# A change to a kernel

A Trainium2 kernel in raw Bass. Each change is traced through the code before it is run; then its result is given, and at the end why.

## The inputs

From the reference program:

~~~python
D_MODEL = 1024
BATCH = 1
SEQ = 512
DEPTH = 2
GRID_W = 64
CTX_LEN = 256
MLA_HEADS = 8
MLA_NOPE = 64
MLA_ROPE = 32
MLA_V = 64
MLA_QK = MLA_NOPE + MLA_ROPE
MLA_WIDTH = MLA_HEADS * MLA_V
Q_RANK = 256
KV_RANK = 128
SC_WIDTH = 256
SC_K = 3
CF_WIDTH = 256
CF_K = 31
D_MIX = MLA_WIDTH + SC_WIDTH + CF_WIDTH
IN_SPLITS = (Q_RANK, KV_RANK, MLA_ROPE, MLA_WIDTH, SC_WIDTH, SC_WIDTH, SC_WIDTH, SC_WIDTH, 2 * CF_WIDTH, CF_WIDTH)
D_IN = Q_RANK + KV_RANK + MLA_ROPE + MLA_WIDTH + 4 * SC_WIDTH + 3 * CF_WIDTH
ROPE_THETA = 10000.0
Q_BLOCK = 128
EPS = 1e-6
LN_EPS = 1e-5
DEPTH_2 = 1
HEAD_DIM = 64
N_HEADS_DIL = 8
N_HEADS_FOX = 8
D_DIL = N_HEADS_DIL * HEAD_DIM
D_FOX = N_HEADS_FOX * HEAD_DIM
D_MIX_2 = D_DIL + D_FOX
D_IN_2 = 3 * D_DIL + 3 * D_FOX + N_HEADS_FOX
DILATED_BRANCHES = ((128, 1), (512, 4), (2048, 16))
SEG = 128
BLOCK_Q = 128
N_BUCKETS = 32
MAX_DISTANCE = 2048
N_GROUPS = 4
EXPERTS_PER_GROUP = 8
N_EXPERTS = N_GROUPS * EXPERTS_PER_GROUP
D_EXPERT = 256
def setup_inputs(seed=0):
    out = dict(first_inputs(seed))
    for name, value in second_inputs(seed + 1).items():
        if name != "x":
            out[name + "_2"] = value
    return out
def setup_inputs(seed=0):
    import zlib
    import numpy as np
    out = dict(_drawn_inputs(seed))
    spreads = {}
    factors = {'q_norm_w': 8.0,
     'kv_norm_w': 5.466,
     'q_head_norm_w': 8.0,
     'k_head_norm_w': 8.0,
     'cf_conv_b': 3.1,
     'cf_ln_w': 4.962,
     'cf_ln_b': 4.354,
     'cf_pw_b': 3.43,
     'out_norm_dil_2': 4.054,
     'out_norm_fox_2': 3.52,
     'ffn_norm_2': 3.076,
     'b_router_group_2': 8.0,
     'b_router_expert_2': 8.0,
     'final_norm_2': 2.739}
    for name, (base, spread) in spreads.items():
        noise = np.random.default_rng([zlib.crc32(name.encode()), seed]).standard_normal(out[name].shape)
        drawn = base * np.exp(spread * noise) if base else spread * noise
        out[name] = __import__('jax').numpy.asarray(drawn.astype(out[name].dtype))
    for name, factor in factors.items():
        out[name] = (out[name] * factor).astype(out[name].dtype)
    return out
~~~

## The kernel

This version passes the check below. Parts that the changes do not touch are left out, as marked.

~~~python
from contextlib import ExitStack
import numpy as np
import concourse.bass as bass
from concourse import mybir
F32 = mybir.dt.float32
F32R = mybir.dt.float32r
I32 = mybir.dt.int32
U32 = mybir.dt.uint32
ACT = mybir.ActivationFunctionType
ALU = mybir.AluOpType
AX = mybir.AxisListType
NX = 512
NC = 256
NT = NX + NC
D = 1024
KT = 8
HEADS = 8
QK = 96
# ... lines 19 to 29 left out
SMALL = {}
def _small_columns():
    at = 0
# ... lines 33 to 39 left out
class Queue:
    def __init__(self, sem):
        self.sem, self.count, self.ops = sem, 0, []
    def __call__(self, make, *after, signal=True):
        self.ops.append((_tokens(after), make, (self.sem, 1) if signal else None))
# ... lines 45 to 48 left out
    def dma(self, out, src, slot, *after):
        slot.count += 16
        self.ops.append((_tokens(after), lambda e: e.dma_start(out, src), (slot.sem, 16)))
        return (slot.sem, slot.count)
    def last(self):
        return (self.sem, self.count)
# ... lines 55 to 57 left out
    def run(self, e, ops, seen):
        for op in ops:
            if op[0] == "register":
                _, name, ap, after, top = op
# ... lines 62 to 64 left out
            if op[0] == "guard":
                _, test, body, raised = op
# ... lines 67 to 73 left out
            after, make, signal = op
# ... lines 75 to 79 left out
            if signal:
                ins.then_inc(*signal)
# ... lines 82 to 87 left out
class Buf:
    def __init__(self, ap, slot=None):
        self.ap, self.free, self.slot, self.was = ap, [], slot, None
class Ring:
    def __init__(self, bufs):
        self.bufs = list(bufs)
    def take(self):
        b = self.bufs.pop(0)
        assert b.free is not None, "taken before its last readers are known"
        b.was, b.free = b.free, None
        self.bufs.append(b)
        return b
    def hold(self):
        b = self.take()
        self.bufs.remove(b)
        return b
    def release(self, b):
        self.bufs.append(b)
# ... lines 106 to 115 left out
def plan(items, base, end):
# ... lines 117 to 119 left out
    for _ in range(20000):
        placed = []
        for name, size, a, b in sorted(items, key=lambda x: weight[x[0]]):
            size = (size + 31) // 32 * 32
            spans = sorted((o, o + s) for _, o, s, p, q in placed if not (q < a or b < p))
            at = base
            for lo, hi in spans:
                if at + size <= lo:
                    break
                at = max(at, hi)
# ... lines 130 to 138 left out
def setup(nc, ctx, dram):
    K = Ctx()
    K.nc, K.d = nc, dram
    sem = lambda name: ctx.enter_context(nc.semaphore(name))
    K.pe, K.act, K.dve, K.pool, K.sp = (Queue(sem(n)) for n in ("s_pe", "s_act", "s_dve", "s_pool", "s_sp"))
    K.slot = lambda name: Slot(sem(name))
    kb = 1024
    row = NT * 4
    items = [
        ("ident", 512, 0, 199), ("ones", 512, 0, 199), ("ctab", 512, 0, 99), ("stab", 512, 0, 99),
        ("small", 4 * SMALL["n"], 0, 99), ("c2T", 1024, 0, 75), ("nhalf", 64, 0, 199),
        ("mod", 4 * 8 * 2 * 4, 0, 99), ("rope_w", 4 * 128, 0, 99), ("rope_t", 4 * 512, 0, 99),
        ("whead", 32, 0, 99), ("stat", 4 * 256, 0, 199),
        ("raw", 2 * 4 * kb, 0, 130), ("whi", 2 * 4 * kb, 0, 113), ("wlo", 2 * 4 * kb, 0, 113),
        ("xc", 8 * row, 0, 0), ("wmod0", 64 * kb, 0, 0), ("wmod1", 64 * kb, 40, 49),
        ("wgate0", 16 * kb, 10, 10), ("wgate1", 16 * kb, 60, 60), ("modrow", 2 * kb, 0, 75),
        ("tmpa", 5 * 3264, 0, 25), ("tmpc", 5 * 3264, 40, 75),
        ("tmpe", 5 * 3264, 90, 100),
        ("x1", 8 * 512 * 4, 40, 100), ("xc1", 8 * 256 * 4, 40, 50), ("xr", 3 * row, 40, 40),
    ]
    for l, a in ((0, 0), (1, 50)):
        nt = 6 if l == 0 else 4
        r = row if l == 0 else 512 * 4
        items += [
            (f"hh{l}", 8 * row, a, a + 20), (f"hl{l}", 8 * row, a, a + 20),
            (f"cqw{l}", 3 * row, a + 10, a + 25), (f"krT{l}", row, a + 10, a + 10), (f"krN{l}", 6 * 32 * 4, a + 10, a + 25),
            (f"wkr{l}", 1024, a + 10, a + 10), (f"wkrh{l}", 1024, a + 10, a + 10), (f"wkrl{l}", 1024, a + 10, a + 10),
            (f"wuq{l}", 6 * kb, a + 10, a + 25), (f"wukv{l}", 4 * kb, a + 10, a + 25), (f"pw{l}", 2 * kb, a + 10, a + 25),
            (f"glu{l}", 2 * 828 * 4, a + 10, a + 25), (f"z{l}", 2 * 798 * 4, a + 10, a + 25),
            (f"scp{l}", 2 * 772 * 4, a + 10, a + 20), (f"scz{l}", 772 * 4, a + 10, a + 20),
            (f"qN{l}", nt * 768 * 4, a + 25, a + 30), (f"kN{l}", 6 * 768 * 4, a + 25, a + 30),
            (f"vN{l}", 6 * 512 * 4, a + 25, a + 30),
            (f"ybh{l}", 4 * r, a + 10, a + 40), (f"ybl{l}", 4 * r, a + 10, a + 40),
# ... lines 172 to 179 stand in the diff
        ("wf", 256, 100, 110), ("wfh", 256, 100, 110), ("wfl", 256, 100, 110),
        ("tmpf", 4 * 2 * kb, 110, 130), ("fC", 2 * kb, 110, 120), ("self", 4 * kb, 110, 110), ("sel", 4 * kb, 110, 120),
        ("vdil", 8 * kb, 110, 113), ("vfox", 8 * kb, 110, 120), ("q2", 16 * kb, 110, 120), ("k2", 8 * kb, 110, 120),
        ("tab", 3 * 2 * kb, 110, 113), ("lnn", 2 * kb, 110, 113), ("tri", 2 * kb, 110, 120),
        ("P2", 4 * 2 * kb, 110, 120), ("PT2", 16 * kb, 110, 120),
        ("y2h", 16 * kb, 110, 130), ("y2l", 16 * kb, 110, 130),
        ("wo2d", 32 * kb, 114, 130), ("wo2f", 32 * kb, 114, 130),
        ("row1", 4 * kb, 130, 139), ("row2", 4 * kb, 150, 199), ("kept", 4 * (3 * (GROUPS + MORE) + 24), 131, 199), ("ctl", 64, 131, 199), ("h2N", 16 * kb, 131, 139), ("h2T", 16 * kb, 131, 139),
        ("wr", 8 * 36 * 4, 131, 139), ("rt", 12 * kb, 131, 139), ("rc", 4 * kb, 131, 139),
        ("xg", 4 * 4 * kb, 140, 149), ("xg2_", 2 * 4 * kb, 140, 149), ("XT", 2 * 4 * kb, 140, 149), ("XT2_", 4 * kb, 140, 149),
        ("he", 4 * kb, 140, 149), ("Y", 3 * 4 * kb, 140, 149), ("Y2_", 2 * 4 * kb, 140, 149),
        ("yin", 4 * 8 * kb, 150, 199),
    ] + [(f"we{i}", 24 * kb, 130 if i < 2 else 131, 149) for i in range(5)]
    base = 16512
    K.at = plan(items, base, 229344)
    def sb(name, shape, dt=F32, where=None, skip=0):
        return nc.alloc_sbuf_tensor_at(name, shape, dt, offset=K.at[where or name] + skip)
    K.sb = sb
    return K
class Weights:
    def __init__(self, K, srcs):
        self.K, self.srcs, self.done = K, srcs, []
        self.raw = [Buf(K.sb(f"raw{i}", [128, 1024], F32, "raw", 4096 * i), K.slot(f"s_raw{i}")) for i in range(2)]
        self.hi = [Buf(K.sb(f"whi{i}", [128, 1024], F32R, "whi", 4096 * i)) for i in range(2)]
        self.lo = [Buf(K.sb(f"wlo{i}", [128, 1024], F32R, "wlo", 4096 * i)) for i in range(2)]
# ... lines 205 to 212 left out
    def split(self):
        K, i = self.K, len(self.done)
        if i >= len(self.srcs):
            return
        raw, hi, lo = self.raw[i % 2], *self.place.get(i, (self.hi[i % 2], self.lo[i % 2]))
        t_hi = K.act(lambda e: e.activation(hi.ap[:, :], raw.ap[:, :], ACT.Copy), self.loaded[i], hi.free)
        t_lo = K.pool(lambda e: e.tensor_tensor(lo.ap[:, :], raw.ap[:, :], hi.ap[:, :].bitcast(F32), ALU.subtract),
                      self.loaded[i], t_hi, lo.free)
        raw.free = [t_hi, t_lo]
# ... lines 222 to 227 left out
class Pair:
    def __init__(self, hi, lo, t_hi, t_lo):
        self.hi, self.lo, self.t_hi, self.t_lo = hi, lo, t_hi, t_lo
def mm3(K, dst, ws, xs, m=128):
    tok = None
    n = len(ws)
    for k in range(n):
        w, x = ws[k], xs[k]
        for a, b, need, p in ((w.hi, x.hi, (w.t_hi, x.t_hi), 0), (w.hi, x.lo, (x.t_lo,), 1), (w.lo, x.hi, (w.t_lo,), 2)):
            for j, (o, c, cols) in enumerate(dst):
                start, stop = k == 0 and p == 0, k == n - 1 and p == 2
                tok = K.pe(lambda e, o=o, a=a, b=b, c=c, cols=cols, start=start, stop=stop:
                           e.matmul(o, a, b[:, c:c + cols], start=start, stop=stop),
                           *need, signal=stop and j == len(dst) - 1)
    return tok
def tile_pairs(w, m=128):
    hi, lo, t_hi, t_lo = w
    return [Pair(hi.ap[:, 128 * k:128 * k + m], lo.ap[:, 128 * k:128 * k + m], t_hi, t_lo) for k in range(KT)]
def begin(K):
    nc, d = K.nc, K.d
    pe, act, dve, pool, sp = K.pe, K.act, K.dve, K.pool, K.sp
    sb = K.sb
    K.ident = sb("ident", [128, 128])
    K.ones = sb("ones", [128, 128])
    K.ctab = sb("ctab", [128, 4, 32])
    K.stab = sb("stab", [128, 4, 32])
    K.small = sb("small", [128, SMALL["n"]])
    K.c2T = sb("c2T", [128, KT, 32])
    K.nhalf = sb("nhalf", [128, 16])
    K.mod = sb("mod", [128, 4, KT, 2])
    K.rope_w = sb("rope_w", [128, 4, 32])
    K.rope_t = sb("rope_t", [128, 4, 4, 32])
    K.stat = sb("stat", [128, 256])
    K.modrow = sb("modrow", [128, 512])
    K.t_small = sp.dma(K.small[:, :], d["small"], K.slot("s_small"))
    K.t_ident = sp.dma(K.ident[:, :], d["ident"], K.slot("s_ident"))
    K.t_tab = [sp.dma(K.ctab[:, :, :], d["ctab"], K.slot("s_ctab")), sp.dma(K.stab[:, :, :], d["stab"], K.slot("s_stab"))]
    K.t_ones = dve(lambda e: e.memset(K.ones[:, :], 1.0))
    K.t_nhalf = dve(lambda e: e.memset(K.nhalf[:, :], -0.5))
    t = dve(lambda e: e.memset(K.c2T[:, :, :], 0.0))
# ... lines 268 to 274 stand in the diff
    at = SMALL[name] + n * l + i
    return K.small[:, at:at + cols]
def mod_shift_scale(K, l, wm, t_wm):
    pe, act, dve = K.pe, K.act, K.dve
    s = K.ps.take()
    for k in range(KT):
        for j in range(4):
            tok = pe(lambda e, k=k, j=j: e.matmul(s.ap[32 * j:32 * j + 32, 0:512], K.c2T[:, k, :], wm[:, k, 512 * j:512 * j + 512],
                                                  start=k == 0, stop=k == KT - 1, skip_group_check=True),
                     K.t_c2, t_wm[k], s.was if k == 0 else None, signal=k == KT - 1 and j == 3)
    K.t_wm_read = tok
    t = act(lambda e: e.activation(K.modrow[:, :], s.ap[:, 0:512], ACT.Copy), tok, K.t_mod_read)
    s.free = [t]
    s2 = K.ps.take()
    for q in range(4):
        tok = pe(lambda e, q=q: e.transpose(s2.ap[:, 128 * q:128 * q + 128], K.modrow[:, 128 * q:128 * q + 128], K.ident[:, :]),
                 t, K.t_ident, s2.was if q == 0 else None, signal=q == 3)
    K.t_mod_read = [tok]
    view = s2.ap[:, 0:512].rearrange("p (t j r) -> p t j r", t=4, j=4)
    out = []
    for j in range(4):
        b = small(K, "b_mod", l, 24, 8 * (j // 2) + 4 * (j % 2), 4).unsqueeze(2).to_broadcast([128, 4, 2])
        dst = K.mod[:, 0 if j < 2 else 3, 4 * (j % 2):4 * (j % 2) + 4, :]
        out.append(dve(lambda e, dst=dst, j=j, b=b: e.tensor_tensor(dst, view[:, :, j, 0:2], b, ALU.add), tok, K.t_small))
    s2.free = [out[-1]]
    nw = small(K, "norm_w", l, 8, 0, 8).unsqueeze(2).to_broadcast([128, KT, 2])
    t = dve(lambda e: e.tensor_scalar(K.mod[:, 3, :, :], K.mod[:, 3, :, :], 1.0, None, ALU.add), out[-1])
    K.t_mod = [dve(lambda e: e.tensor_tensor(K.mod[:, 1, :, :], K.mod[:, 3, :, :], nw, ALU.mult), t)]
def mod_gate(K, l):
# ... lines 304 to 306 left out
    toks = []
# ... lines 308 to 317 left out
        g.free = [tok]
    t = act(lambda e: e.activation(K.modrow[:, :], s.ap[:, 0:512], ACT.Copy), tok, K.t_mod_read)
    s.free = [t]
    s2 = K.ps.take()
    for q in range(4):
        tok = pe(lambda e, q=q: e.transpose(s2.ap[:, 128 * q:128 * q + 128], K.modrow[:, 128 * q:128 * q + 128], K.ident[:, :]),
                 t, s2.was if q == 0 else None, signal=q == 3)
    K.t_mod_read = [tok]
    view = s2.ap[:, 0:512].rearrange("p (t j r) -> p t j r", t=4, j=4)
    for c in range(2):
        b = small(K, "b_mod", l, 24, 16 + 4 * c, 4).unsqueeze(2).to_broadcast([128, 4, 2])
        dst = K.mod[:, 2, 4 * c:4 * c + 4, :]
        t = dve(lambda e, dst=dst, c=c, b=b: e.tensor_tensor(dst, view[:, :, c, 0:2], b, ALU.add), tok, K.t_gate_read)
        t = dve(lambda e, dst=dst, c=c: e.tensor_tensor(dst, view[:, :, 2 + c, 0:2], dst, ALU.add), t)
    s2.free = [t]
    K.t_gate = t
class Norm:
    def __init__(self, K, nt, d=D, eps=EPS, nk=KT, ring=None):
        self.K, self.nt, self.d, self.eps, self.nk, self.k = K, nt, d, eps, nk, 0
        self.ring = ring or K.ps
        self.s = self.ring.hold()
    def add(self, sq, tok):
        K, k = self.K, self.k
# ... lines 341 to 347 left out
        K, n = self.K, self.nt
        t = K.dve(lambda e: e.tensor_scalar(ms, self.s.ap[:, 0:n], 1.0 / self.d, self.eps, ALU.mult, ALU.add), self.tok, *after)
        self.s.free = [t]
# ... lines 351 to 357 left out
        tok = K.pe(lambda e, g=g, i=i: e.matmul(s.ap[:, 128 * i:128 * i + 128], K.ones[:, :], g.ap, start=True, stop=True),
                   t, s.was if i == 0 else None)
        g.free = [tok]
    return s, tok
def modulate(K, l, xs, t_xs, segs, rb, t_rb, hh, hl, tmps, after):
    out = []
    n = segs[-1][0] + segs[-1][1]
    for k in range(KT):
# ... lines 366 to 373 left out
        for c, m, v in segs:
            t_lo = K.dve(lambda e, b=b, k=k, c=c, m=m, v=v: e.scalar_tensor_tensor(
                hl[:, k, c:c + m], b.ap[:, c:c + m], K.mod[:, 0, k, v:v + 1], hh[:, k, c:c + m].bitcast(F32), ALU.add, ALU.subtract),
                t_hi, after)
        b.free = [t_hi, t_lo]
# ... lines 379 to 382 left out
def tmp_ring(K, name, n, width=816):
    return Ring([Buf(K.sb(f"{name}_{i}", [128, width], F32, name, 4 * width * i)) for i in range(n)])
def first_layer_block(K, l, hT, wt, w0, tmps, bg):
    pe, act, dve, pool, sp, d = K.pe, K.act, K.dve, K.pool, K.sp, K.d
    both = l == 0
    n_own = NT if both else NX
    segs = [(0, NX), (NX, NC)] if both else [(0, NX)]
    all_segs = [(0, NX), (NX, NC)]
    nt_q = 6 if both else 4
    sb = lambda name, shape, dt=F32: K.sb(name + str(l), shape, dt)
# ... lines 393 to 395 left out
    after = K.free_a
# ... lines 397 to 411 left out
    ga, gc = sb("ga", [128, 4, n_own]), sb("gc", [128, 2, n_own])
# ... lines 413 to 419 left out
    def product(i, m=128, cols=None, pairs=None):
        s = K.ps.take()
        dst = [(s.ap[0:m, c:c + n], c, n) for c, n in (cols or segs)]
        ws = pairs or tile_pairs(wt.get(i), m)
        ws2 = [Pair(p.hi, p.lo, [p.t_hi, s.was], p.t_lo) for p in ws[:1]] + ws[1:]
        tok = mm3(K, dst, ws2, hT)
        if pairs is None:
            hi, lo, _, _ = wt.done[i]
# ... lines 428 to 437 left out
        s.free = [t2]
# ... lines 439 to 441 left out
        b.free = [norms[name].add(b.ap, t2)]
    st.cqw = [None] * 3
    stat = K.stat
# ... lines 445 to 456 left out
        s.free = b.free = [t]
# ... lines 458 to 475 left out
    def split_y(k, src, t_src, buf, hi, lo):
        t_hi = act(lambda e: e.activation(hi, src, ACT.Copy), t_src, K.free_y)
        t_lo = pool(lambda e: e.tensor_tensor(lo, src, hi.bitcast(F32), ALU.subtract), t_src, t_hi, K.free_y)
        buf.free = [t_hi, t_lo]
# ... lines 480 to 512 left out
    t_g = [None] * 6
    def ev_g(s, tok, name, i):
        dst = ga[:, i, :] if name == "ga" else gc[:, i, :]
        j = i if name == "ga" else 4 + i
        t_g[j] = act(lambda e: e.activation(dst, s.ap[:, 0:n_own], ACT.Silu), tok, K.free_g)
        s.free = [t_g[j]]
    conv_bg = conv()
    more = lambda n: [next(conv_bg, None) for _ in range(n)]
    for at, (name, i) in enumerate(TILES):
        cols = all_segs if name == "ckv" else segs
        s, tok = product(w0 + at, cols=cols)
# ... lines 524 to 527 left out
        elif name in ("ga", "gc"):
# ... lines 529 to 550 left out
    K.t_h_read = pe.last()
    more(62)
    qN, kN, vN = sb("qN", [128, nt_q, HEADS, QK]), sb("kN", [128, 6, HEADS, QK]), sb("vN", [128, 6, 512])
    after = K.free_q = [K.t_h_read, act.last(), dve.last()]
# ... lines 555 to 558 left out
        t_kr2.append(act(lambda e, i=i, b=b: e.activation(b.ap[:, 0:32], krN[:, i, :], ACT.Square, accum_out=krS[:, i:i + 1]), st.t_krN, b.was))
        b.free = [t_kr2[-1]]
    t_q, t_k, t_v = [None] * 6, [None] * 6, [None] * 6
    def rope(x, i, q):
# ... lines 563 to 569 left out
        def go(t):
            b = tmps.take()
            o = b.ap[:, 0:32 * h].rearrange("p (h c) -> p h c", c=32)
            for a in range(2):
                t1 = pool(lambda e, a=a: e.tensor_tensor(o[:, :, 16 * a:16 * a + 16], x[:, :, 16 - 16 * a:32 - 16 * a],
# ... lines 575 to 580 left out
    for i in range(6):
# ... lines 582 to 584 left out
        cols = slice(128 * i, 128 * i + 128)
# ... lines 586 to 599 left out
        t_v[i] = act(lambda e, i=i, sk_=sk_: e.activation(vN[:, i, :], sk_.ap[:, 512:1024], ACT.Copy, scale=rkv[:, i:i + 1]), tok_k, after)
        t = dve(lambda e, b2=b2, ss=ss: e.tensor_reduce(ss[:, 8:16], b2.ap[:, 0:512].rearrange("p (h c) -> p h c", c=64), AX.X, ALU.add), t_k2, K.st_free[i % 2])
        b2.free = [t]
        t = dve(lambda e, ss=ss, i=i: e.tensor_scalar(ss[:, 8:16], ss[:, 8:16], krS[:, i:i + 1], None, ALU.add), t, t_kr2[i])
        lo = 8
        if has_q:
# ... lines 606 to 610 left out
            lo = 0
        t = dve(lambda e, ss=ss, lo=lo: e.tensor_scalar(ss[:, lo:16], ss[:, lo:16], 1.0 / QK, EPS, ALU.mult, ALU.add), t)
        t_r = pool(lambda e, ss=ss, rs=rs, lo=lo: e.tensor_tensor(rs[:, lo:16], ss[:, lo:16], K.nhalf[:, lo:16], ALU.pow), t, K.t_nhalf)
        t = dve(lambda e, ff=ff, rs=rs, i=i: e.tensor_scalar(ff[:, 8:16], rs[:, 8:16], rkv[:, i:i + 1], None, ALU.mult), t_r, st.t_rkv)
        if has_q:
            t1 = dve(lambda e, ff=ff, rs=rs, i=i: e.tensor_scalar(ff[:, 0:8], rs[:, 0:8], rq[:, i:i + 1], None, ALU.mult), t_r, st.t_rq)
        t2 = dve(lambda e, i=i, ff=ff, sk_=sk_: e.tensor_tensor(kN[:, i, :, 0:64], sk_.ap[:, 0:512].rearrange("p (h c) -> p h c", c=64),
                                                                ff[:, 8:16].unsqueeze(2).to_broadcast([128, 8, 64]), ALU.mult), t, tok_k, t_v[i], after)
        sk_.free = [t2, t_v[i]]
# ... lines 620 to 622 left out
        t_k[i] = [t2, t4]
# ... lines 624 to 632 left out
    K.free_rope = [pool.last()]
# ... lines 634 to 647 left out
        b.free = [nz.add(b.ap, t2)]
    s.free = [t]
    t_r = nz.finish(stat[:, 40:40 + nn // 128], stat[:, 48:48 + nn // 128], K.free_stat)
    db = tmps.take()
    diag = [Buf(db.ap[:, 128 * q:128 * q + 128]) for q in range(6)]
    rb, t_rb = across(K, stat[:, 48:54], t_r, nn // 128, diag, db.was)
    db.free = [t_rb]
    t_zs = [None, None]
    for k in range(2):
        for c, n, o in zc:
            t = dve(lambda e, k=k, c=c, n=n, o=o: e.tensor_tensor(z[:, k, o:o + n], z[:, k, o:o + n], rb.ap[:, c:c + n], ALU.mult), t_rb)
            t_zs[k] = act(lambda e, k=k, n=n, o=o: e.activation(z[:, k, o:o + n], z[:, k, o:o + n], ACT.Silu,
                                                               scale=small(K, "ln_w", l, 2, k), bias=small(K, "ln_b", l, 2, k)), t)
    rb.free = [t]
    for f in range(2):
        s = K.ps.take()
        for c, n, o in zc:
            for k in range(2):
                tok = pe(lambda e, s=s, c=c, n=n, o=o, k=k, f=f: e.matmul(s.ap[:, c:c + n], pw[:, k, 128 * f:128 * f + 128], z[:, k, o:o + n],
                                                                         start=k == 0, stop=k == 1), t_zs, t_pw, s.was, signal=k == 1)
        b = tmps.take()
        t = dve(lambda e, b=b, f=f, s=s: e.scalar_tensor_tensor(b.ap[:, 0:nn], s.ap[:, 0:nn], small(K, "pw_b", l, 2, f), gc[:, f, :], ALU.add, ALU.mult),
                tok, t_g[4 + f], b.was)
        s.free = [t]
        split_y(6 + f, b.ap[:, 0:nn], t, b, ybh[:, 2 + f, :], ybl[:, 2 + f, :])
    K.free_stat = [pool.last(), dve.last(), act.last()]
    attention(K, l, qN, kN, vN, t_q, t_k, t_v, ga, t_g, yp)
    return yp
def attention(K, l, qN, kN, vN, t_q, t_k, t_v, ga, t_g, yp):
# ... lines 677 to 824 stand in the diff
    for f in range(KT):
        s = K.ps.take()
        ws = tile_pairs(wt.get(w0 + f))
        ws[0] = Pair(ws[0].hi, ws[0].lo, [ws[0].t_hi, s.was], ws[0].t_lo)
        tok = mm3(K, [(s.ap[:, c:c + n], c, n) for c, n, _ in segs], ws, yp)
        hi, lo, _, _ = wt.done[w0 + f]
        hi.free, lo.free = [tok], [tok]
        if pend:
            pend()
        t = []
        src, t_src = xs(f)
        for c, n, v in segs:
            t.append(dve(lambda e, c=c, n=n, v=v, src=src, s=s, f=f: e.scalar_tensor_tensor(
                out(f, c, n), s.ap[:, c:c + n], K.mod[:, 2, f, v:v + 1], src(c, n), ALU.mult, ALU.add), tok, t_src, K.t_gate, K.free_x))
        s.free = [t[-1]]
        pend = each(f, t)
    pend()
    K.t_gate_read = dve.last()
def first_block(K):
    pe, act, dve, pool, sp, d, sb = K.pe, K.act, K.dve, K.pool, K.sp, K.d, K.sb
    begin(K)
    K.s_wkr, K.s_wuq, K.s_wukv, K.s_pw = (K.slot("s_" + n) for n in ("wkr", "wuq", "wukv", "pw"))
    K.s_gate = [K.slot(f"s_gate{i}") for i in range(2)]
    s_mod = [K.slot(f"s_mod{i}") for i in range(KT)]
    xc = sb("xc", [128, KT, NT])
# ... lines 850 to 861 left out
    M = K.moe = Ctx()
    M.h2d = K.nc.dram_tensor("h2d", [NX, D], F32).ap()
    M.meta = K.nc.dram_tensor("meta", [ROWS, 4], F32).ap()
    M.ybuf = K.nc.dram_tensor("ybuf", [2 * NX, D], F32).ap()
    M.t_meta0 = act.dma(M.meta.rearrange("(g p) w -> g (p w)", p=128), d["empty"], K.slot("s_meta0"))
    K.w2 = len(srcs)
# ... lines 868 to 872 left out
    K.free_rope, K.free_stat, K.st_free, K.stat_free = [], [], [[], []], [[], [], [], []]
    K.t_gate_read, K.free_x = None, []
    stat = K.stat
    tmps = tmp_ring(K, "tmpa", 5)
    both = [(0, NX, 0), (NX, NC, 1)]
# ... lines 878 to 881 left out
        b.free = [N.add(b.ap, t)]
    t_r = N.finish(stat[:, 0:6], stat[:, 8:14])
    K.t_mod_free = []
    for l in range(2):
        n_own = NT if l == 0 else NX
# ... lines 887 to 890 left out
        db.free = [t_rb]
# ... lines 892 to 897 left out
        K.t_mod_free = [act.last(), dve.last()]
        K.free_a = K.free_y = K.free_g = [pe.last(), act.last(), dve.last(), pool.last()]
        K.gate_after = K.free_a
# ... lines 901 to 925 left out
        K.free_x = fence
# ... lines 927 to 939 left out
        K.free_x = [pe.last(), act.last(), dve.last(), pool.last()]
        t_r = N.finish(stat[:, 0:N.nt], stat[:, 8:8 + N.nt], K.free_stat)
    K.tmps = tmps
    return x1, t_x1, t_r
NE, DE = 32, 256
PAIRS, GROUPS = 16, 32
# ... lines 946 to 949 left out
RC = dict(desc4=0, desc32=4, thr=36, base=40, over=72, ids=104, pow2=136, nth=152, tri=160, n=288)
def second_block(K, x1, t_x1, t_r, out):
    pe, act, dve, pool, sp, d, sb, nc = K.pe, K.act, K.dve, K.pool, K.sp, K.d, K.sb, K.nc
    stat, wt = K.stat, K.wt
# ... lines 954 to 965 left out
    db.free = [t_rb]
# ... lines 967 to 969 left out
    for k in range(KT):
# ... lines 971 to 973 left out
        t_hi = act(lambda e, k=k, b=b: e.activation(hh[:, k, :], b.ap[:, 0:NX], ACT.Copy), t, start)
        t_lo = pool(lambda e, k=k, b=b: e.tensor_tensor(hl[:, k, :], b.ap[:, 0:NX], hh[:, k, :].bitcast(F32), ALU.subtract), t, t_hi, start)
        b.free = [t_hi, t_lo]
        hT.append(Pair(hh[:, k, :], hl[:, k, :], t_hi, t_lo))
    rb.free = [t]
# ... lines 979 to 984 left out
        t_xN.append(act(lambda e, s=s, t_=t_: e.activation(xN[:, t_, :], s.ap[:, :], ACT.Copy), tok, start))
        s.free = [t_xN[-1]]
    K.bk = Ring([Buf(b.ap[:, 512 * i:512 * i + 512]) for b in K.ps.bufs for i in range(2)])
    for i, b in enumerate(K.bk.bufs):
        b.free = K.ps.bufs[i // 2].free
    bk = K.bk
    after = fence()
    tmps = tmp_ring(K, "tmpf", 4, 512)
    for b in tmps.bufs:
        b.free = after
    s = bk.take()
    tok = mm3(K, [(s.ap[0:8, 0:NX], 0, NX)], [Pair(wfh[:, k, :], wfl[:, k, :], [t_wfh, s.was], t_wfl) for k in range(KT)], hT)
    fa, fb, fc = tmps.take(), tmps.take(), tmps.take()
    A, B_, C_ = fa.ap[0:8, :], fb.ap[0:8, :], fc.ap[0:8, :]
    t = dve(lambda e, s=s: e.tensor_scalar(A, s.ap[0:8, 0:NX], small2[0:8, 16:17], None, ALU.add), tok, t_small2, fa.was)
    s.free = [t]
# ... lines 1001 to 1008 left out
    t0 = dve(lambda e: e.memset(fC[:, :].bitcast(F32), 0.0), after)
    t_c = act(lambda e: e.activation(fC[0:8, :], C_, ACT.Copy), t, t0)
    t1 = dve(lambda e: e.tensor_tensor(B_, C_, fC[0:8, :].bitcast(F32), ALU.subtract), t_c)
    t_fC = [t_c, act(lambda e: e.activation(fC[32:40, :], B_, ACT.Copy), t1, t0)]
    fa.free = fb.free = fc.free = [t_fC[1], t]
# ... lines 1014 to 1022 left out
        b.free = after
# ... lines 1024 to 1029 left out
        for e_ in range(2):
# ... lines 1031 to 1033 left out
    P = Ring([Buf(sb(f"P2_{i}", [128, 512], F32, "P2", 2048 * i)) for i in range(4)])
    for b in P.bufs:
        b.free = after
    PT = sb("PT2", [128, 2, T2, 512])
# ... lines 1038 to 1040 left out
    heads, S, Pn, t_pt = {}, {}, {}, []
# ... lines 1042 to 1044 left out
    def values_chunk(which, at):
        banks = [bk.take() for _ in range(T2)]
        for kk in range(4):
            hi, lo, t_hi, t_lo = wt.get(at + kk)
            for t_ in range(T2):
                for j in range(2):
                    x = hT[2 * kk + j]
                    c = slice(128 * t_, 128 * t_ + 128)
                    for p, (a, b, need) in enumerate(((x.hi, hi, (x.t_hi, t_hi, banks[t_].was)), (x.lo, hi, (x.t_lo,)), (x.hi, lo, (t_lo,)))):
                        last = kk == 3 and j == 1 and p == 2
                        tok = pe(lambda e, t_=t_, a=a, b=b, c=c, j=j, kk=kk, p=p, last=last: e.matmul(
                            banks[t_].ap[:, :], a[:, c], b.ap[:, 512 * j:512 * j + 512], start=kk == 0 and j == 0 and p == 0, stop=last),
                            need, signal=last or (t_ == T2 - 1 and j == 1 and p == 2))
# ... lines 1058 to 1062 left out
    def tile_product(p, which, at):
# ... lines 1064 to 1066 left out
        for c in range(4):
            for k in (2 * c, 2 * c + 1):
                for a, b, need, q in ((w[k].hi, hT[k].hi, (w[k].t_hi, hT[k].t_hi), 0), (w[k].hi, hT[k].lo, (hT[k].t_lo,), 1), (w[k].lo, hT[k].hi, (w[k].t_lo,), 2)):
                    tok = pe(lambda e, a=a, b=b, k=k, q=q: e.matmul(s.ap[:, :], a, b, start=k == 0 and q == 0, stop=k == KT - 1 and q == 2),
                             need, signal=k == KT - 1 and q == 2)
            if c < 3:
                yield
        hi, lo, _, _ = wt.done[at]
        hi.free, lo.free = [tok], [tok]
        i = p % 2
        need = qk_read.get(p - 2, after)
# ... lines 1078 to 1097 left out
        b.tok = pool(lambda e: e.tensor_tensor(b.ap[:, :], b.ap[:, :], lnn[:, :], ALU.add), t, t_lnn)
        tab_of[h] = b
    tab_of = {}
    units = [(p, e_, i) for p in range(HEADS) for e_ in range(2) for i in range(T2)]
    def scores(u):
        p, e_, i = units[u]
        q, k = heads[p][0][e_], heads[p][1]
        fox = p >= 4
        s = bk.take()
        n, w = 128 * (i + 1), max(256, 128 * (i + 1))
        c = slice(128 * i, 128 * i + 128)
        jobs = [(q.hi[:, c], k.hi, (q.t_hi, k.t_hi, t_z, s.was)), (q.hi[:, c], k.lo, (k.t_lo,)), (q.lo[:, c], k.hi, (q.t_lo,))]
        if fox:
            jobs.append((sel[:, 2 * (p - 4) + e_, :], fC, (t_sel, t_fC)))
        for j, (a, b, need) in enumerate(jobs):
            tok = pe(lambda e, j=j, a=a, b=b: e.matmul(s.ap[:, 0:w], a, b[:, 0:w], start=j == 0, stop=j == len(jobs) - 1), need, signal=j == len(jobs) - 1)
        qk_read[p] = [tok]
        c0 = 192 + 8 * (u % 4)
        P_ = P.take()
        if fox:
            tab, t_tab = tri[:, 512 - n:512], t_tri
        else:
            b = tab_of[2 * p + e_]
            tab, t_tab = b.ap[:, 512 - n:512], b.tok
        t = dve(lambda e: e.tensor_tensor_reduce(P_.ap[:, 0:n], s.ap[:, 0:n], tab, 1.0, -3.0e38, ALU.add, ALU.max, stat[:, c0:c0 + 1]),
                tok, t_tab, P_.was, K.stat_free[u % 4])
        s.free = [t]
        if not fox and i == 3:
            b.free = [t]
        t = dve(lambda e: e.tensor_scalar(stat[:, c0 + 1:c0 + 2], stat[:, c0:c0 + 1], -1.0, None, ALU.mult), t)
        t = act(lambda e: e.activation(P_.ap[:, 0:n], P_.ap[:, 0:n], ACT.Exp, bias=stat[:, c0 + 1:c0 + 2], accum_out=stat[:, c0 + 2:c0 + 3]), t)
        Pn[u] = [P_, t, c0, n, None]
    def normalise(u):
        P_, t, c0, n, _ = Pn[u]
        t = dve(lambda e: e.reciprocal(stat[:, c0 + 3:c0 + 4], stat[:, c0 + 2:c0 + 3]), t)
        t = pool(lambda e: e.tensor_scalar(P_.ap[:, 0:n], P_.ap[:, 0:n], stat[:, c0 + 3:c0 + 4], 0.0, ALU.mult, ALU.add), t)
        Pn[u][4] = t
        K.stat_free[u % 4] = [t]
    def turn_p(u):
        p, e_, i = units[u]
        P_, _, _, n, t = Pn[u]
        s = bk.take()
        for kt in range(i + 1):
            tok = pe(lambda e, kt=kt: e.transpose(s.ap[:, 128 * kt:128 * kt + 128], P_.ap[:, 128 * kt:128 * kt + 128], K.ident[:, :]), t, s.was, signal=kt == i)
        P_.free = [tok]
        dst = PT[:, e_, 0:i + 1, 128 * i:128 * i + 128]
        src = s.ap[:, 0:n].rearrange("p (t q) -> p t q", q=128)
# ... lines 1145 to 1148 left out
        s.free = [t1]
# ... lines 1150 to 1153 left out
        for kt in range(T2):
# ... lines 1155 to 1163 left out
        t_hi = act(lambda e: e.activation(yh[:, p, :], s.ap[:, :], ACT.Copy, scale=w), tok, after)
# ... lines 1165 to 1214 left out
    def last_part(product):
        M = K.moe
# ... lines 1217 to 1493 left out
def raises(ops, sem):
    n = 0
    for op in ops:
        if op[0] == "guard":
            n += sum(by for _, _, by in op[3])
        elif op[0] != "register" and op[2] and op[2][0].num == sem.num:
            n += 1
    return n
def experts(K, xN, t_x, out):
# ... lines 1503 to 1524 left out
    def gather(b, g, slot):
        t = slot.token()
        pool.ops.append((_tokens([b.was, M.t_list, M.t_h2d]), lambda e: e.indirect_dma_start(
            out=b.ap[:, :], out_offset=None, in_=M.h2d, in_offset=bass.IndirectOffsetOnAxis(ap=M.tok[:, g:g + 1], axis=0),
            bounds_check=NX - 1, oob_is_err=False), (slot.sem, 16)))
# ... lines 1530 to 1580 left out
    def scatter(y, g, slot, *after):
        t = slot.token()
        pool.ops.append((_tokens(after), lambda e: e.indirect_dma_start(
            out=M.ybuf, out_offset=bass.IndirectOffsetOnAxis(ap=M.row[:, g:g + 1], axis=0), in_=y.ap[:, :], in_offset=None,
            bounds_check=2 * NX - 1, oob_is_err=False), (slot.sem, 16)))
# ... lines 1586 to 1818 left out
~~~

## The check

Each version is built for the chip and then run in the instruction-level simulator with its race detector on. The run must end, and the outputs must be finite and agree with the reference within bounds. A version can fail by a data race, a semaphore race, a deadlock, NaN or inf, wrong values, a read of memory that it has not written, or a refusal by the build. The simulator fills memory that was never written with NaN and refuses most reads of bytes that still belong to an earlier tile. The race detector takes semaphore waits and drains, with what follows from them, as order. Queue order serves between TensorE's matmuls and transposes, except in the row-tile case below; on another engine it does not order a compute instruction's write after an earlier compute instruction's read, whatever the distance. It also counts as data races, when nothing orders them, two engines on one PSUM bank and 32-partition quadrant, reads included; two matmuls from different row tiles of one tiling mode into one bank and quadrant; and two Pool instructions in which different Q7 cores both read or both write the same 16 partitions, the cores being counted from each operand's start partition. A wait on an engine's compute instruction covers its earlier compute instructions. Most reads of SBUF or PSUM bytes last written under another tensor's name are refused, padding included.

## Change 1, to the kernel above

~~~diff
--- before.py
+++ after.py
@@ -172,8 +172,8 @@
             (f"yah{l}", 4 * r, a + 30, a + 40), (f"yal{l}", 4 * r, a + 30, a + 40),
             (f"ga{l}", 4 * r, a + 20, a + 30), (f"gc{l}", 2 * r, a + 20, a + 25),
             (f"qT{l}", 4 * r, a + 30, a + 30), (f"kT{l}", 4 * row, a + 30, a + 30),
-            (f"P{l}", 3 * row, a + 30, a + 30), (f"PT{l}", 12 * 2 * kb, a + 30, a + 30),
-            (f"PTc{l}", 4 * kb if l == 0 else 32, a + 30, a + 30),
+            (f"P{l}", 4 * row, a + 30, a + 30), (f"PTa{l}", 12 * kb, a + 30, a + 30), (f"PTb{l}", 6 * kb, a + 30, a + 30),
+            (f"PTc{l}", 4 * kb if l == 0 else 32, a + 30, a + 30), (f"og{l}", 3 * kb, a + 30, a + 30),
         ]
     items += [
         ("small2", 4 * SMALL2["n"], 0, 199), ("xN", 16 * kb, 100, 199), ("hh2", 16 * kb, 100, 113), ("hl2", 16 * kb, 100, 113),
@@ -268,7 +268,8 @@
     K.t_c2 = act(lambda e: e.activation(K.c2T[:, :, 0:2],
                                         K.small[:, SMALL["c"]:SMALL["c"] + 16].rearrange("p (k v) -> p k v", v=2),
                                         ACT.Silu), K.t_small, t)
-    K.ps = Ring([Buf(K.ctx.enter_context(nc.psum_tensor(f"ps{i}", [128, 1024], F32))) for i in range(4)])
+    K.psum = K.ctx.enter_context(nc.psum_tensor("ps", [128, 4096], F32))
+    K.ps = Ring([Buf(K.psum[:, 1024 * i:1024 * i + 1024]) for i in range(4)])
     K.s_rope = K.slot("s_rope")
     K.t_mod_read = []
 def small(K, name, l, n, i=0, cols=1):
@@ -677,148 +678,158 @@
     pe, act, dve, pool = K.pe, K.act, K.dve, K.pool
     both = l == 0
     n_own = NT if both else NX
-    nt_q = n_own // 128
     sm = float(np.float32(QK) ** np.float32(-0.5))
     after = [pe.last(), act.last(), dve.last(), pool.last()]
+    ring = lambda name, n, shape: Ring([Buf(K.sb(f"{name}{l}_{i}", [128, *shape], F32, f"{name}{l}", 4 * int(np.prod(shape)) * i)) for i in range(n)])
     qT = K.sb(f"qT{l}", [128, 2, 2, n_own], F32R)
     kT = K.sb(f"kT{l}", [128, 2, 2, NT], F32R)
-    P = Ring([Buf(K.sb(f"P{l}_{i}", [128, NT], F32, f"P{l}", 4 * NT * i)) for i in range(3)])
-    for b in P.bufs:
-        b.free = list(after)
-    PT = K.sb(f"PT{l}", [128, 2, 6, 512])
-    PTc = K.sb(f"PTc{l}", [128, 2, 2, 256]) if both else None
+    P, PT0, PT1, gate = ring("P", 4, (NT,)), ring("PTa", 4, (6, 128)), ring("PTb", 2, (6, 128)), ring("og", 3, (256,))
+    PTc = ring("PTc", 2, (2, 256)) if both else None
+    for r in (P, PT0, PT1, gate) + ((PTc,) if both else ()):
+        for b in r.bufs:
+            b.free = after
+    ps = K.psum
+    S2 = [Buf(ps[:, o:o + NT]) for o in (0, 1024)]
+    G = Ring([Buf(ps[:, 512 * i:512 * i + 512]) for i in range(4, 8)])
+    for b in S2 + G.bufs:
+        b.free = after
     yah, yal = K.sb(f"yah{l}", [128, 4, n_own], F32R), K.sb(f"yal{l}", [128, 4, n_own], F32R)
     stat = K.stat
-    t_pv = [after, after]
-    heads, units = {}, []
-    for h in range(HEADS):
-        units += [(h, i) for i in range(4)] + ([(h, 4)] if both else [])
-    S, Pn = {}, {}
+    qs = stat[:, 60:61]
+    t_qs = dve(lambda e: e.tensor_scalar(qs, small(K, "qh_w", l, 1), sm, None, ALU.mult), after, K.t_small)
+    per = 5 if both else 4
+    units = [(h, i) for h in range(HEADS) for i in range(per)]
+    heads, Pn, PTs = {}, {}, {}
     def turn(h):
         b = h % 2
         need = heads[h - 2][2] if h >= 2 else after
-        out = []
-        for src, toks, dst, name, nt in ((qN, t_q, qT, "qh_w", nt_q), (kN, t_k, kT, "kh_w", 6)):
-            s = K.ps.take()
-            for i in range(nt):
-                tok = pe(lambda e, i=i, s=s, src=src: e.transpose(s.ap[0:QK, 128 * i:128 * i + 128], src[:, i, h, :], K.ident[:, :]),
-                         toks[i], s.was if i == 0 else None, signal=i == nt - 1)
-            w = small(K, name, l, 1)[0:QK, :]
-            n = 128 * nt
-            hi, lo = dst[0:QK, b, 0, 0:n], dst[0:QK, b, 1, 0:n]
-            t_hi = act(lambda e, s=s, hi=hi, w=w, n=n: e.activation(hi, s.ap[0:QK, 0:n], ACT.Copy, scale=w), tok, need)
+        heads[h] = [[None, None], [None, None], None]
+        pieces = [(1, 0), (1, 4), (0, 0)] + ([(0, 4)] if both else [])
+        for which, t0 in pieces:
+            src, toks, dst = ((qN, t_q, qT), (kN, t_k, kT))[which]
+            w = (qs if which == 0 else small(K, "kh_w", l, 1))[0:QK, :]
+            nt = 4 if t0 == 0 else 2
+            s = G.take()
+            for j in range(nt):
+                tok = pe(lambda e, j=j, s=s, src=src, t0=t0: e.transpose(s.ap[0:QK, 128 * j:128 * j + 128], src[:, t0 + j, h, :], K.ident[:, :]),
+                         toks[t0 + j], s.was if j == 0 else None, signal=j == nt - 1)
+            c, n = 128 * t0, 128 * nt
+            hi, lo = dst[0:QK, b, 0, c:c + n], dst[0:QK, b, 1, c:c + n]
+            t_hi = act(lambda e, s=s, hi=hi, w=w, n=n: e.activation(hi, s.ap[0:QK, 0:n], ACT.Copy, scale=w), tok, need, t_qs)
             t_lo = dve(lambda e, s=s, hi=hi, lo=lo, w=w, n=n: e.scalar_tensor_tensor(lo, s.ap[0:QK, 0:n], w, hi.bitcast(F32), ALU.mult, ALU.subtract), t_hi, need)
             s.free = [t_lo]
-            out.append(Pair(hi, lo, t_hi, t_lo))
-        heads[h] = [out[0], out[1], None]
+            heads[h][which][t0 // 4] = (t_hi, t_lo)
+            yield
     def scores(u):
         h, i = units[u]
-        q, k, _ = heads[h]
-        s = S[u] = K.ps.take()
+        b = h % 2
+        tq, tk = heads[h][0][i // 4], heads[h][1]
+        s = S2[u % 2]
         if i < 4:
             jobs = [(i, [(0, 0, NX), (512, NX, NC)])]
         else:
-            jobs = [(4, [(0, NX, NC)]), (5, [(512, NX, NC)])]
+            jobs = [(4, [(0, NX, NC)]), (5, [(256, NX, NC)])]
         for n, (t, outs) in enumerate(jobs):
-            qh, ql = q.hi[:, 128 * t:128 * t + 128], q.lo[:, 128 * t:128 * t + 128]
-            for p, (a, b, need) in enumerate(((qh, k.hi, (q.t_hi, k.t_hi, s.was)), (qh, k.lo, (k.t_lo,)), (ql, k.hi, (q.t_lo,)))):
+            qh, ql = qT[0:QK, b, 0, 128 * t:128 * t + 128], qT[0:QK, b, 1, 128 * t:128 * t + 128]
+            tkh = [x[0] for x in (tk if i < 4 else tk[1:])]
+            tkl = [x[1] for x in (tk if i < 4 else tk[1:])]
+            for p, (a, x, need) in enumerate(((qh, 0, (tq[0], tkh, s.free)), (qh, 1, (tkl,)), (ql, 0, (tq[1],)))):
                 for o, c, w in outs:
-                    tok = pe(lambda e, o=o, c=c, w=w, a=a, b=b, p=p: e.matmul(s.ap[:, o:o + w], a, b[:, c:c + w], start=p == 0, stop=p == 2),
+                    tok = pe(lambda e, o=o, c=c, w=w, a=a, x=x, p=p: e.matmul(s.ap[:, o:o + w], a, kT[0:QK, b, x, c:c + w], start=p == 0, stop=p == 2),
                              need, signal=p == 2 and n == len(jobs) - 1 and o == outs[-1][0])
         heads[h][2] = [tok]
         c0 = 192 + 8 * (u % 4)
         P_ = P.take()
-        v = K.stat_free[u % 4]
-        if i < 4:
-            spans = [(slice(0, NT), slice(0, NT))]
-        else:
-            spans = [(slice(0, 256), slice(0, 256)), (slice(512, 768), slice(256, 512))]
-        for j, (a, b) in enumerate(spans):
-            t = dve(lambda e, a=a, j=j: e.tensor_reduce(stat[:, c0 + j:c0 + j + 1], s.ap[:, a], AX.X, ALU.max), tok, v)
-        n = len(spans)
-        t = dve(lambda e: e.tensor_scalar(stat[:, c0 + 2:c0 + 2 + n], stat[:, c0:c0 + n], -sm, None, ALU.mult), t)
-        for j, (a, b) in enumerate(spans):
-            t1 = act(lambda e, a=a, b=b, j=j: e.activation(P_.ap[:, b], s.ap[:, a], ACT.Exp, scale=sm, bias=stat[:, c0 + 2 + j:c0 + 3 + j],
-                                                           accum_out=stat[:, c0 + 4 + j:c0 + 5 + j]), t, P_.was)
+        n, w = (1, NT) if i < 4 else (2, NC)
+        t = dve(lambda e: e.tensor_reduce(stat[:, c0:c0 + n], s.ap[:, 0:n * w].rearrange("p (n w) -> p n w", w=w), AX.X, ALU.max, negate=True),
+                tok, K.stat_free[u % 4])
+        for j in range(n):
+            t1 = act(lambda e, j=j: e.activation(P_.ap[:, w * j:w * j + w], s.ap[:, w * j:w * j + w], ACT.Exp, bias=stat[:, c0 + j:c0 + j + 1],
+                                                 accum_out=stat[:, c0 + 2 + j:c0 + 3 + j]), t, P_.was)
         s.free = [t1]
-        Pn[u] = [P_, t1, c0, spans, None]
+        Pn[u] = [P_, t1, c0, n, w]
     def normalise(u):
-        P_, t, c0, spans, _ = Pn[u]
-        n = len(spans)
-        t = dve(lambda e: e.reciprocal(stat[:, c0 + 6:c0 + 6 + n], stat[:, c0 + 4:c0 + 4 + n]), t)
-        for j, (a, b) in enumerate(spans):
-            t1 = pool(lambda e, b=b, j=j: e.tensor_scalar(P_.ap[:, b], P_.ap[:, b], stat[:, c0 + 6 + j:c0 + 7 + j], 0.0, ALU.mult, ALU.add), t)
-        Pn[u][4] = t1
+        P_, t, c0, n, w = Pn[u]
+        t = dve(lambda e: e.reciprocal(stat[:, c0 + 4:c0 + 4 + n], stat[:, c0 + 2:c0 + 2 + n]), t)
+        for j in range(n):
+            t1 = pool(lambda e, j=j: e.tensor_scalar(P_.ap[:, w * j:w * j + w], P_.ap[:, w * j:w * j + w], stat[:, c0 + 4 + j:c0 + 5 + j], 0.0, ALU.mult, ALU.add), t)
+        Pn[u][1] = t1
         K.stat_free[u % 4] = [t1]
     def turn_p(u):
         h, i = units[u]
-        P_, _, _, _, t = Pn[u]
-        e_ = h % 2
-        s = K.ps.take()
+        P_, t, _, _, _ = Pn.pop(u)
         if i < 4:
-            for kt in range(6):
-                tok = pe(lambda e, kt=kt: e.transpose(s.ap[:, 128 * kt:128 * kt + 128], P_.ap[:, 128 * kt:128 * kt + 128], K.ident[:, :]),
-                         t, s.was, signal=kt == 5)
-            dst = PT[:, e_, :, 128 * i:128 * i + 128]
-            src = s.ap[:, 0:768].rearrange("p (t q) -> p t q", q=128)
+            d = (PT0, PT1)[h % 2].take()
+            jobs = [([128 * j for j in range(4)], d.ap[:, 0:4, :]), ([512, 640], d.ap[:, 4:6, :])]
         else:
-            for kt in range(2):
-                for j in range(2):
-                    o = 128 * (2 * kt + j)
-                    tok = pe(lambda e, o=o, kt=kt, j=j: e.transpose(s.ap[:, o:o + 128], P_.ap[:, 256 * j + 128 * kt:256 * j + 128 * kt + 128], K.ident[:, :]),
-                             t, s.was, signal=kt == 1 and j == 1)
-            dst = PTc[:, e_, :, :].rearrange("p t q -> p (t q)")
-            src = s.ap[:, 0:512]
+            d = PTc.take()
+            jobs = [([256 * j + 128 * kt for kt in range(2) for j in range(2)], d.ap[:, :, :])]
+        done = []
+        for n, (cols, dst) in enumerate(jobs):
+            s = G.take()
+            for j, c in enumerate(cols):
+                tok = pe(lambda e, s=s, j=j, c=c: e.transpose(s.ap[:, 128 * j:128 * j + 128], P_.ap[:, c:c + 128], K.ident[:, :]),
+                         t, s.was if j == 0 else None, signal=j == len(cols) - 1)
+            src = s.ap[:, 0:128 * len(cols)].rearrange("p (t q) -> p t q", q=dst.shape[2])
+            if (u + n) % 2:
+                t1 = act(lambda e, dst=dst, src=src: e.activation(dst, src, ACT.Copy), tok, d.was)
+            else:
+                t1 = dve(lambda e, dst=dst, src=src: e.tensor_copy(dst, src), tok, d.was)
+            s.free = [t1]
+            done.append(t1)
         P_.free = [tok]
-        if u % 2:
-            t1 = act(lambda e: e.activation(dst, src, ACT.Copy), tok, t_pv[0])
-        else:
-            t1 = dve(lambda e: e.tensor_copy(dst, src), tok, t_pv[0])
-        s.free = [t1]
-        t_pt.append(t1)
-    def values(p):
-        s = K.ps.take()
-        for kt in range(6):
+        PTs[u] = (d, done)
+    def values(u):
+        h, i = units[u]
+        p = h // 2
+        pt = [PTs.pop(u - per), PTs.pop(u)]
+        s = G.take()
+        c, n = 128 * i, 128 if i < 4 else NC
+        kts = range(6) if i < 4 else (4, 5)
+        for kt in kts:
             for e_ in range(2):
-                h = 2 * p + e_
-                tok = pe(lambda e, kt=kt, e_=e_, h=h: e.matmul(s.ap[64 * e_:64 * e_ + 64, 0:512], vN[:, kt, 64 * h:64 * h + 64], PT[:, e_, kt, :],
-                                                               start=kt == 0, stop=kt == 5, skip_group_check=True),
-                         t_pt, t_v, s.was, signal=kt == 5 and e_ == 1)
-        if both:
-            for kt in (4, 5):
-                for e_ in range(2):
-                    h = 2 * p + e_
-                    tok = pe(lambda e, kt=kt, e_=e_, h=h: e.matmul(s.ap[64 * e_:64 * e_ + 64, 512:768], vN[:, kt, 64 * h:64 * h + 64], PTc[:, e_, kt - 4, :],
-                                                                   start=kt == 4, stop=kt == 5, skip_group_check=True),
-                             signal=kt == 5 and e_ == 1)
-        t_pv[0] = [tok]
-        t_pt.clear()
-        o = s.ap[:, 0:n_own]
-        t = dve(lambda e: e.tensor_tensor(o, o, ga[:, p, :], ALU.mult), tok, t_g[p])
-        t_hi = act(lambda e: e.activation(yah[:, p, :], o, ACT.Copy), t, after)
-        t_lo = dve(lambda e: e.tensor_tensor(yal[:, p, :], o, yah[:, p, :].bitcast(F32), ALU.subtract), t, t_hi, after)
-        s.free = [t_lo]
+                d, t = pt[e_]
+                o = 64 * (h - 1 + e_)
+                tok = pe(lambda e, kt=kt, e_=e_, d=d, o=o: e.matmul(
+                    s.ap[64 * e_:64 * e_ + 64, 0:n], vN[:, kt, o:o + 64], d.ap[:, kt - kts[0], :],
+                    start=kt == kts[0], stop=kt == 5, skip_group_check=True), t, t_v, s.was, signal=kt == 5 and e_ == 1)
+        pt[0][0].free = pt[1][0].free = [tok]
+        b = gate.take()
+        t = dve(lambda e: e.tensor_tensor(b.ap[:, 0:n], s.ap[:, 0:n], ga[:, p, c:c + n], ALU.mult), tok, t_g[p], b.was)
+        s.free = [t]
+        hi, lo = yah[:, p, c:c + n], yal[:, p, c:c + n]
+        t_hi = act(lambda e: e.activation(hi, b.ap[:, 0:n], ACT.Copy), t, after)
+        t_lo = pool(lambda e: e.tensor_tensor(lo, b.ap[:, 0:n], hi.bitcast(F32), ALU.subtract), t, t_hi, after)
+        b.free = [t_hi, t_lo]
         yp[p] = Pair(yah[:, p, :], yal[:, p, :], t_hi, t_lo)
-    t_pt = []
-    turn(0)
-    scores(0)
-    scores(1)
-    normalise(0)
+    for _ in turn(0):
+        pass
     n = len(units)
-    per = n // HEADS
+    nxt = turn(1)
+    for u in range(3):
+        scores(u)
+        normalise(u) if u < 2 else None
     for u in range(n):
-        if u + 1 < n:
-            normalise(u + 1)
+        h, i = units[u]
         if u + 2 < n:
-            if units[u + 2][1] == 0:
-                pass
-            scores(u + 2)
-        if u >= 1 and u % (2 * per) == 0:
-            values(u // (2 * per) - 1)
+            normalise(u + 2)
+        if i < 2:
+            next(nxt, None)
+            if i or h == 0:
+                for _ in nxt:
+                    pass
+        elif i >= per - 2 and h + 2 < HEADS:
+            if i == per - 2:
+                nxt = turn(h + 2)
+            next(nxt)
+        if u + 3 < n:
+            scores(u + 3)
         turn_p(u)
-        if u % per == 1 and u // per + 1 < HEADS:
-            turn(u // per + 1)
-    values(HEADS // 2 - 1)
+        if u and units[u - 1][0] % 2:
+            values(u - 1)
+    values(n - 1)
+    for b in K.ps.bufs:
+        b.free = [pe.last(), act.last(), dve.last(), pool.last()]
 def residual(K, l, wt, w0, yp, xs, t_xs, segs, out, each):
     pe, act, dve = K.pe, K.act, K.dve
     pend = None
~~~

### Trace

1. Hunks in order.
- `items`: `P` grows to 4 rows; `PT` is replaced by `PTa` (12 KiB), `PTb` (6 KiB) and `og` (3 KiB).
- `begin`: one PSUM tensor `ps` [128, 4096]; `K.ps` holds four 1024-column slices.
- `attention` head: rings P, PT0, PT1, gate, PTc; `S2` at columns 0 and 1024; `G` on banks 4 to 7; new `qs = stat[:, 60:61]`.
- `turn`: a generator over pieces, one G bank each.
- `scores`: `S2[u % 2]`, context outputs at columns 0 and 256, negated max.
- `normalise`: new stat columns.
- `turn_p`: destination from rings, two G banks.
- `values`: per unit, through `gate`, with the lo half on Pool.
- New driver loop, and a final `free` for `K.ps`.

2. SBUF. Ring sizes: P 4×3072 = 4·row, PTa 4×3072 = 12 KiB, PTb 2×3072 = 6 KiB, og 3×1024, PTc 2×2048 = 4 KiB. Each matches its item. The old sum was 9+24 = 33 KiB and the new one is 12+12+6+3 = 33 KiB, so the total is unchanged.

3. PSUM layout. 4096 fp32 is all 8 banks. S2[0] is columns 0..767 (banks 0, 1) and S2[1] is 1024..1791 (banks 2, 3). G is banks 4 to 7, with no overlap. Score outputs 0:512 and 512:768 each stay inside one bank. For i = 4, jobs 4 and 5 share one bank at 0:256 and 256:512. The Trainium skill, PSUM — Partial Sum Buffer, states that a `first_mm` matmul clears bits over the bank but not data. Job 4's three matmuls are all issued before job 5's `start`, so its sum survives. All first uses wait on `after`. Lines 1165 to 1493 may use `K.bk` views of the new slices; they are left out.

4. `qs`. Is column 60 in use? Printed users take 0:14, 40:54 and 192 up. Lines 445 to 456 and 586 to 599 are left out. The write waits on `after`, which covers all four engines. In layer 1 it is rewritten behind that layer's own `after`. Readers: ACT waits on `t_qs`, and DVE `t_lo` waits on `t_hi`, which follows it. Since q now carries `sm`, the scores are scaled, and `Exp` with bias −max and scale 1 gives the same softmax.

5. Driver, per = 5. Prologue: turn(0), then scores 0, 1, 2 and normalise 0, 1.
- u=0 (h0, i0): all of turn(1) runs, with `need = after`. scores(3).
- u=1: scores(4), head 0's last unit, sets `heads[0][2]`.
- u=2: scores(5) is head 1, already turned.
- u=3 (i = per−2): turn(2) piece 1; `need = heads[0][2]` is the token from scores(4). It writes b=0, which head 0 has finished reading.
- u=4: piece 2. u=5: one `next`, piece 3; `i or h == 0` is false. u=6: piece 4 and exhaustion. u=7: scores(10) is head 2, with all pieces present.
- h=6, 7: no new turn. turn(7) starts at h5 i3 and ends at h6 i1.

For per = 4 (three pieces): turn(h+2) starts at i=2. Head h's last scores, unit 4h+3, was issued at u=4h, so `need` is final. Pieces come at i=2, i=3 and the next head's i=0. scores(4h+8) is issued at u=4h+5, after the drain in that same trip. The bare `next(nxt)` is called only twice per generator, so no StopIteration escapes. `tq = heads[h][0][0]` is set.

6. P ring, 4 buffers. scores(u+3) takes the buffer of unit u−1, whose `free` was set by turn_p(u−1) in the previous trip. At u=0 it is the fourth fresh buffer. `P_.free = [tok]` is the last transpose, and it covers the earlier ones. The Exp waits on `P_.was`.

7. S2. scores(u) waits on `s.free`, which is the last Exp of unit u−2. That Exp waited on the DVE reduce, so both readers are covered. Within a unit the DVE reduce precedes ACT by token `t`, so two engines never meet on the bank. Stat slot u%4: scores(u+3) uses the slot of u−1, whose normalise ran at trip u−3 and set `stat_free` to the Pool token. That token follows the reciprocal, which follows the Exp, so columns c0..c0+5 are safe.

8. PT rings. PT0 has 4 buffers: head 0's i=0..3 take all of them. They are freed by values of head 1's unit i, issued at trip u+1 after turn_p.
- per=5: values(5..8) run at trips 6..9, and head 2's i=0 takes at trip 10. Every buffer is free.
- per=4: values(4..7) run at trips 5..8. Head 2's i=0 at trip 8 takes buffer 0, freed at trip 5. Buffer 3 is needed at trip 11.

PT1 has 2 buffers: i=0 and i=1 take them, and values(i=0) is issued at the end of the i=1 trip, before i=2 takes. For the next odd head everything is long free. PTc has 2 buffers: head 0 takes at trip 4 and head 1 at trip 9; values(9) runs at trip 10 and head 2 takes at trip 14. The assertion in `take` never fires. Both copies into `d` wait on `d.was` and write disjoint slices 0:4 and 4:6. `done` holds both tokens.

9. G ring. Each take sets `free` before the next take. Each bank has these readers: in `turn`, ACT then DVE, ordered by `t_hi`, with `free = [t_lo]`; in `turn_p`, one engine per bank; in `values`, DVE only. Only the first transpose waits on `s.was`, and the later ones follow it on the TensorE queue. Every wait names an instruction already emitted, so no cycle can form.

10. `values` indices. h is odd, `o = 64*(h-1+e_)`, and `pt[0]` is unit u−per, the even head with the same i. `n = 128 if i < 4 else NC`. For i=4, c = 512 and n = 256. PTc's layout (kt, j·128+q) equals the old one: the columns list is 0, 256, 128, 384, and `rearrange` with q=256 gives t=kt. `d.ap[:, kt - 4, :]` is 256 wide. The two accumulation groups sit on partitions 0:64 and 64:128, which are different quadrants and column tiles of the same row tile. The last call is `values(n-1)`; values(n−2) ran at trip n−1.

11. Gate path. DVE reads one PSUM input and one SBUF input and writes `b`, waiting on `b.was`. ACT writes `hi`. Pool reads SBUF only, with all operands from partition 0, and waits on `t_hi`. Consecutive Pool instructions use the same cores on the same partitions. `yp[p]` ends with the tokens of the pair's last unit, and a wait on those covers the earlier ACT and Pool writes. Pool reading an F32R tile through `.bitcast(F32)` and writing `lo` is an SBUF-only operation.

12. Hand-back. `K.ps` buffers get `free` from the last instruction of all four engines. The last PE instruction is a signalled matmul. `residual` therefore waits for every G and S2 reader. Reuse of the `og` and `PT` bytes by later names depends on fences in left-out lines; the printed `K.free_x` and `K.free_a` lists include `pool.last()`.

13. `negate=True` on `tensor_reduce` is new. The Trainium skill does not say whether the builder accepts it; nothing printed refuses it.

14. Weighing. No fault follows from the printed lines. The riskiest new access is the rewrite of `qT`/`kT` half b while scores run three units ahead. It is closed by `need = heads[h - 2][2]`, which is final when the generator starts (step 5). The remaining doubts are `negate` and stat column 60 against unseen users. The forecast is a pass.

Verdict before the run: it passes the check (chance of passing: 77 in 100).

### Result

The version passed the check.

## Why change 1 passed

A near version failed with a data race:

~~~text
PsumBankConflict: PSUM bank conflict (core 0): PE WRITE(ps) and the earlier Activation READ(ps) both use PSUM bank 5, partitions 0-31, and nothing orders them: the earlier instruction is Activation instruction #111 and engine PE is only synchronized with Activation instructions through #110.
Prior Instruction I-12142 : ACT Activation wait:S[s_pe]>=77 out=[dt.float32r@qT0_98_set+512:[[3072, 96], [1, 256]]] in=[dt.float32@ps_set+2560:[[4096, 96], [1, 256]], 0, dt.float32@stat_59_set+60:[[256, 96], [1, 1]], 0] func=ActivationFunctionType.Copy  update:S[s_act]++1
[cut]
~~~

From that version to this one:

~~~diff
--- before.py
+++ after.py
@@ -690,7 +690,7 @@
             b.free = after
     ps = K.psum
-    S3 = [Buf(ps[:, o:o + NT]) for o in (0, NT, 2048)]
-    G = Ring([Buf(ps[:, 512 * i:512 * i + 512]) for i in (5, 6, 7)])
-    for b in S3 + G.bufs:
+    S2 = [Buf(ps[:, o:o + NT]) for o in (0, 1024)]
+    G = Ring([Buf(ps[:, 512 * i:512 * i + 512]) for i in range(4, 8)])
+    for b in S2 + G.bufs:
         b.free = after
     yah, yal = K.sb(f"yah{l}", [128, 4, n_own], F32R), K.sb(f"yal{l}", [128, 4, n_own], F32R)
@@ -725,8 +725,7 @@
         b = h % 2
         tq, tk = heads[h][0][i // 4], heads[h][1]
-        s = S3[u % 3]
-        kx, kc = (256, 0) if u % 3 == 1 else (0, 512)
+        s = S2[u % 2]
         if i < 4:
-            jobs = [(i, [(kx, 0, NX), (kc, NX, NC)])]
+            jobs = [(i, [(0, 0, NX), (512, NX, NC)])]
         else:
             jobs = [(4, [(0, NX, NC)]), (5, [(256, NX, NC)])]
@@ -749,7 +748,7 @@
                                                  accum_out=stat[:, c0 + 2 + j:c0 + 3 + j]), t, P_.was)
         s.free = [t1]
-        Pn[u] = [P_, t1, c0, n, w, (kx, kc)]
+        Pn[u] = [P_, t1, c0, n, w]
     def normalise(u):
-        P_, t, c0, n, w, _ = Pn[u]
+        P_, t, c0, n, w = Pn[u]
         t = dve(lambda e: e.reciprocal(stat[:, c0 + 4:c0 + 4 + n], stat[:, c0 + 2:c0 + 2 + n]), t)
         for j in range(n):
@@ -759,8 +758,8 @@
     def turn_p(u):
         h, i = units[u]
-        P_, t, _, _, _, at = Pn.pop(u)
+        P_, t, _, _, _ = Pn.pop(u)
         if i < 4:
             d = (PT0, PT1)[h % 2].take()
-            jobs = [([at[0] + 128 * j for j in range(4)], d.ap[:, 0:4, :]), ([at[1] + 128 * j for j in range(2)], d.ap[:, 4:6, :])]
+            jobs = [([128 * j for j in range(4)], d.ap[:, 0:4, :]), ([512, 640], d.ap[:, 4:6, :])]
         else:
             d = PTc.take()
~~~

It holds because the score buffers and the `G` ring share no PSUM bank. `for o in (0, 1024)` gives columns 0..767 (banks 0, 1) and 1024..1791 (banks 2, 3), and `range(4, 8)` gives banks 4 to 7. The code needs this because each `Buf` has its own `free`, so a score buffer and a `G` buffer that overlapped would not wait on each other through it.

In the near version `S3` at 2048 spans columns 2048..2815, while `G` on `(5, 6, 7)` starts at 2560, so both use bank 5. With three banks, the fourth piece `(0, 4)` of `turn(0)` wraps to bank 5. That is I-12142, which reads `ps_set+2560`, 256 columns, into `qT0` at +512.

The message as printed does not name the writer. By the code it is `scores(2)`, the first TensorE write to bank 5 after that piece, whose output at `kc = 512` lands on column 2560. It waits on `tq[0]`, the copy of piece `(0, 0)`, and on `s.free`, which is still `after`. That fits order through #110 but not #111.

The message reports two unordered engines on one bank and quadrant. The Trainium skill, PSUM — Partial Sum Buffer, states that two engines there at the same time collide, with status 1004 and mostly wrong data. `S3` at 0 and at 768 also share bank 1, which the message as printed does not report; `S2` has no such sharing. The simulator pass settles nothing about the chip.

The trace in hindsight. Step 3 decided it: it mapped `S2` to banks 0 to 3 and `G` to banks 4 to 7 with no overlap, the layout that the near version broke. Steps 5 to 9 closed the reuse of the rings. Step 14 ranked the `qT`/`kT` rewrite as riskiest, while the near version failed on bank layout.

Steps 3, 4 and 12 rested partly on left-out lines: the later `K.bk` users, other users of stat column 60, and the fences for reused SBUF bytes. Step 13 left `negate=True` open. The pass settles these for the build and the simulator only.

To carry over. When one PSUM tensor is cut by hand into buffers that each keep their own `free` tokens, convert every slice's first and last column to a bank number (512 fp32 columns per bank). Check that no two independently tracked buffers share a bank on the same quadrants, unless waits order all uses of the one before those of the other, as `after` and the hand-back do here for `K.ps`.
